# Forward pass of a hybrid attention, recurrent and mixture-of-experts network

A Trainium2 kernel in Tile, and a series of changes to it. Each change is traced through the code, then its result is given.

The first block interleaves three generators, `rwkv`, `attention` and `modulate`, through `turns`; later parts run a convolutional feed-forward block, two attention branches (`moba`, `diff`) and routed experts. Many weights arrive by DMA in a ring of `raw` slots, and `piece` splits them on the Scalar and Vector engines (GpSimd in place of Vector for pieces named in `rest`) into a high and a low F32R part for matmuls that accumulate in PSUM. PSUM tiles come from two tags, "ps" through `pt()` and "acc" through `at()`. The experts run in groups of `EG` = 4: `gather` picks up to `CAP` = 32 tokens per expert with one-hot matmuls, `times` and `hidden` compute, and `way_back` with `down` adds the result to `x`. Semaphores follow from tracked reads and writes of tiles; `hold` and `tc.issue_after` add a few further edges.

## The inputs

The reference program's inputs, by name, type and shape:

~~~text
x: float32 [1, 256, 1024]
mem: float32 [1, 256, 1024]
rel_bias: float32 [32, 6]
mix_norm_g: float32 [1, 1024]
w_in: float32 [1, 1024, 2176]
w_in_vres: float32 [0, 1024, 16]
attn_q_norm: float32 [1, 64]
attn_k_norm: float32 [1, 64]
attn_sinks: float32 [1, 6]
rwkv_mu: float32 [1, 1280]
rwkv_mu_vres: float32 [0, 16]
rwkv_w0: float32 [1, 384]
rwkv_w2: float32 [1, 32, 384]
rwkv_a0: float32 [1, 384]
rwkv_a2: float32 [1, 32, 384]
rwkv_v0: float32 [0, 384]
rwkv_v2: float32 [0, 16, 384]
rwkv_g2: float32 [1, 64, 384]
rwkv_k_k: float32 [1, 384]
rwkv_k_a: float32 [1, 384]
rwkv_r_k: float32 [1, 6, 64]
rwkv_ln_w: float32 [1, 384]
rwkv_ln_b: float32 [1, 384]
mem_norm_g: float32 [1, 1024]
w_mem_kv: float32 [1, 1024, 512]
mem_q_norm: float32 [1, 64]
mem_k_norm: float32 [1, 64]
w_out: float32 [1, 1024, 1024]
ffn_norm_g: float32 [1, 1024]
w_up: float32 [1, 1024, 5632]
conv_w: float32 [1, 3, 5632]
conv_b: float32 [1, 5632]
w_down: float32 [1, 2816, 1024]
c_2: float32 [1, 1024]
w_ada_2: float32 [1, 1024, 6144]
b_ada_2: float32 [1, 6144]
norm1_g_2: float32 [1, 1024]
w_in_2: float32 [1, 1024, 5120]
lambda_q1_2: float32 [1, 64]
lambda_k1_2: float32 [1, 64]
lambda_q2_2: float32 [1, 64]
lambda_k2_2: float32 [1, 64]
diff_subln_g_2: float32 [1, 128]
w_proj_moba_2: float32 [1, 512, 1024]
w_proj_diff_2: float32 [1, 512, 1024]
w_out_2: float32 [1, 1024, 1024]
norm2_g_2: float32 [1, 1024]
w_group_2: float32 [1, 1024, 4]
b_group_2: float32 [1, 4]
w_expert_2: float32 [1, 1024, 32]
b_expert_2: float32 [1, 32]
w_gate_2: float32 [1, 32, 1024, 512]
w_up_2: float32 [1, 32, 1024, 512]
w_down_2: float32 [1, 32, 512, 1024]
final_g_2: float32 [1024]
~~~

## The kernel

This version passes the check below. Parts that the changes do not touch are left out, as marked.

~~~python
import math
from contextlib import ExitStack
import numpy as np
import concourse.bass as bass
import concourse.tile as tile
from concourse import mybir
F32 = mybir.dt.float32
F32R = mybir.dt.float32r
BF = mybir.dt.bfloat16
I32 = mybir.dt.int32
U32 = mybir.dt.uint32
AF = mybir.ActivationFunctionType
OP = mybir.AluOpType
AX = mybir.AxisListType
PS = bass.MemoryType.PSUM
T = 256
D = 1024
NE = 32
CAP = 32
EG = 4
OC = 64
NMORE = 9
NRAW = 6
NHIS = 4
NEAR = 3
RW = 3
AW = 2
MW = 4
XTB = 4
M0 = 1
GPA = "aa"
SEQ = "PMMMPMMMPMMDGMMDGDDGDDDBGBD"
SQ = 1
E4 = 3
EA = 1
# ... lines 36 to 38 left out
FB = 22
LAM_INIT = 0.8 - 0.6 * math.exp(-0.3 * 0)
HEADS = [0, 2, 4, 1, 3, 5]
def _layout(parts):
    at, n = {}, 0
    for name, w in parts:
        at[name] = (n, n + w)
        n += w
    return at, n
MPAR, NMPAR = _layout([("relb", 6), ("w2", 384), ("lw", 384)])
PAR, NPAR = _layout([
# ... lines 50 to 53 left out
MCST, NMCST = _layout([("tri", 256), ("gmask", 512), ("lev", 384), ("sel", 2), ("hot", 383)])
CST, NCST = _layout([
    ("ident", 128), ("cos", 128), ("sin", 128), ("before", 128),
    ("ones", 128), ("slots", OC), ("i32", 32), ("rows", 2), ("own", EG), ("tok", T),
    ("causal", 128), ("i8", 8),
])
def consts_of_shapes():
    a, am = np.zeros((128, NCST), np.float32), np.zeros((128, NMCST), np.float32)
    def put(name, v):
        z, (lo, hi) = (a, CST[name]) if name in CST else (am, MCST[name])
        v = np.asarray(v, np.float32)
        z[:v.shape[0], lo:hi] = v.reshape(v.shape[0], hi - lo)
# ... lines 66 to 70 left out
    def tri(tt):
        return dec * (((s <= m) & (s > tt)).astype(np.float64) - ((s > m) & (s <= tt)))
# ... lines 73 to 76 left out
    for n in (1, 2, 4, 8, 16, 32):
# ... lines 78 to 80 left out
        levs.append(np.tile(k.T if n == 1 else k, (2, 1)))
# ... lines 82 to 110 left out
def pack_params(p):
    a, am = np.zeros((128, NPAR), np.float32), np.zeros((128, NMPAR), np.float32)
    def put(name, v, rows=128):
        z, (lo, hi) = (a, PAR[name]) if name in PAR else (am, MPAR[name])
        z[:rows, lo:hi] = np.asarray(v).reshape(rows, hi - lo)
    def cols(v):
        return np.asarray(v).reshape(-1, 128).T
    put("mix_g", cols(p["mix_norm_g"]))
# ... lines 119 to 129 left out
    for name, key in (("gq", "attn_q_norm"), ("gk", "attn_k_norm"), ("mgq", "mem_q_norm"), ("mgk", "mem_k_norm")):
        put(name, np.tile(np.asarray(p[key]).reshape(-1), 2))
# ... lines 132 to 146 left out
def body(tc, I, O, dbg=None):
    nc = tc.nc
    dbg = dbg or {}
    with ExitStack() as ctx:
        _body(ctx, tc, nc, I, O, dbg)
def _body(ctx, tc, nc, I, O, dbg):
    V, A, P, SY, G = nc.vector, nc.scalar, nc.tensor, nc.sync, nc.gpsimd
    def pool(stack, name, bufs=1, **kw):
        if kw.get("space") != bass.MemoryType.DRAM:
            kw["reuse_waits"] = "tile"
        return stack.enter_context(tc.tile_pool(name=name, bufs=bufs, **kw))
# ... lines 158 to 165 left out
    kept = keep.tile([128, nk], F32, name="kept")
# ... lines 167 to 169 left out
    x = pool(stx, "xs").tile([128, 2, D], F32, name="x")
# ... lines 171 to 177 left out
    raws = [keep.tile([128, 2048], F32, name=f"raw{i}") for i in range(NRAW)]
    ring = {"raw": list(raws), "hi": [hip.tile([128, 2048], F32R, name=f"hi{i}") for i in range(NHIS)]}
    def slot(k):
        ring[k].append(ring[k].pop(0))
        return ring[k][-1]
    mixc = {}
    def C(name):
        z, (lo, hi) = (cst, CST[name]) if name in CST else (mixc["c"], MCST[name])
        return z[:, lo:hi]
    def R(name, n=None):
        z, (lo, hi) = (par, PAR[name]) if name in PAR else (mixc["p"], MPAR[name])
        return z[:, lo:hi] if n is None else z[:, lo + n:lo + n + 1]
    ident, ones = C("ident"), C("ones")
    turn = {"bank": False, "row": 0, "load": None}
    def row():
        turn["row"] += 1
        return part[f"row{turn['row'] % 3}"]
    def broadcast_row(src, name):
        z = row()
        with tc.issue_after(turn["load"]):
            SY.dma_start(z, src.to_broadcast([128, D]))
        return z
    def dump(name, ap):
        if name in dbg:
            SY.dma_start(dbg[name], ap)
    def pt(name="pt"):
        return psm.tile([128, 512], F32, name=name, tag="ps")
    def at(name="at"):
        return acc.tile([128, 512], F32, name=name, tag="acc")
    def rsqrt(y, v, n, scale=1.0):
        w, u = (small.tile([128, n], F32, name=k, tag=f"{k}{n}") for k in ("rs_w", "rs_u"))
# ... lines 209 to 216 left out
    def squares(ssq, src, n):
        for t in range(2):
            junk = small.tile([128, 512], F32, name="junk", tag="junk", bufs=2)
            z = src[:, t, n * 512:n * 512 + 512]
            if n and t and SQ:
                V.scalar_tensor_tensor(junk, z, 1.0, z, op0=OP.mult, op1=OP.mult, accum_out=ssq[:, n, t:t + 1])
            else:
                A.activation(junk, z, AF.Square, accum_out=ssq[:, n, t:t + 1])
    def square_sums():
        return small.tile([128, 2, 2], F32, name="ssq", tag="ssq")
    def token_rstd(src, ssq):
# ... lines 228 to 231 left out
        ms = small.tile([128, 2], F32, name="ms", tag="ms")
        V.scalar_tensor_tensor(ms, ssq[:, 0, :], D * 1e-6, ssq[:, 1, :], op0=OP.add, op1=OP.add)
        r = small.tile([128, 2], F32, name="rstd", tag="rstd")
        rsqrt(r, ms, 2, math.sqrt(D))
        return r
    def transposed_split(pl, tmp, src, gain, bias, name, j0=0):
        hi = pl.tile([128, 8, T], F32R, name=name + "h", tag="xTh")
        lo = pl.tile([128, 8, T], F32R, name=name + "l", tag="xTl")
# ... lines 240 to 251 left out
    def chunks(z):
        return [z[:, k, :] for k in range(z.shape[1])]
    def split_scaled(pl, src, gain, bias, hi, lo):
# ... lines 255 to 257 left out
        else:
            f = pl.tile([128, T], F32, name="sps", tag="sps", bufs=2)
# ... lines 260 to 262 left out
    def norm_xT(pl, src, gain, bias, name, ssq=None):
        with ExitStack() as st:
            tmp = pool(st, "norm_" + name)
            r = token_rstd(src, ssq)
            xn = src if name == "m" else tmp.tile([128, 2, D], F32, name=name + "n", tag="xn")
# ... lines 268 to 275 left out
    def hold(later, ins):
        tc.add_manual_dep(later, ins.name, mybir.DependencyInfo(mybir.DependencyClass.Sync, mybir.DependencyReason.DATA),
                          reason="memory is short before")
    def piece(srcs, J, behind=None, rest=(), first=0):
        w = sum(s.shape[-1] for s in srcs)
        out, n = [], max(1, 1024 // w)
        m = 2048 // (n * w) * n
        for i0 in range(first, J, m):
            i1 = min(J, i0 + m)
            rv = slot("raw")[:, :(i1 - i0) * w].rearrange("p (j f) -> p j f", f=w)
            c = 0
            for s in srcs:
                turn["load"] = SY.dma_start(rv[:, :, c:c + s.shape[-1]], s[:, i0:i1, :]).ins
                if behind is not None:
                    hold(turn["load"], behind)
                c += s.shape[-1]
            for j0 in range(i0, i1, n):
                k = min(n, i1 - j0)
                hl = slot("hi")
                hv, lv = (z[:, :k * w].rearrange("p (j f) -> p j f", j=k) for z in (hl[:, :1024], hl[:, 1024:]))
                rh = rv[:, j0 - i0:j0 - i0 + k, :]
                A.activation(hv, rh, AF.Copy)
                (G if j0 in rest else V).tensor_tensor(lv, rh, hv.bitcast(F32), op=OP.subtract)
                out.append((j0, k, hv, lv))
        return out
    def raw_piece(src, J, w):
        out, m = [], 2048 // w
        for i0 in range(0, J, m):
            rv = slot("raw").rearrange("p (j f) -> p j f", f=w)
            SY.dma_start(rv, src(i0, i0 + m))
            out += [rv[:, j, :] for j in range(m)]
        return out
    def cols(w, a, b):
        return w.rearrange("(j p) n -> p j n", p=128)[:, :, a:b]
    def token_major(xs, ws, w, off=0, start=True, stop=True, dst=None):
        dst = dst or [at() for _ in range(2)]
        for i in range(len(ws)):
            for t in range(2):
                tile_major(xs, ws, w, dst, t, i, i + 1, off, start, stop)
        return dst
# ... lines 316 to 343 left out
    def head_rstd(pl, src, n, tag):
        sq = pl.tile([128, n * 64], F32, name="hsq", tag="hsq", bufs=2)
        A.activation(sq, src, AF.Square)
        ss = small.tile([128, n], F32, name="hss", tag=f"hss{n}")
        V.tensor_reduce(ss, sq.rearrange("p (h d) -> p h d", d=64), axis=AX.X, op=OP.add)
        V.tensor_scalar(ss, ss, 1.0 / 64, 1e-6, op0=OP.mult, op1=OP.add)
        r = small.tile([128, n], F32, name=tag, tag=tag)
        rsqrt(r, ss, n)
        return r
    def heads(ap, d=64):
        return ap.rearrange("p (h d) -> p h d", d=d)
    def pairs(ap):
        return ap.rearrange("p (c h d) -> p c h d", h=2, d=64)
    def half(h):
        return slice(64 * (h % 2), 64 * (h % 2) + 64)
    def bcast(ap, n):
        return ap[:, :, None].to_broadcast([ap.shape[0], ap.shape[1], n])
    mix = ExitStack()
    mp = pool(mix, "mix")
    cat_h, cat_l = [None] * 8, [None] * 8
    def cat_chunks(pl, name, which):
        h = pl.tile([128, len(which), T], F32R, name=name + "h")
        l = pl.tile([128, len(which), T], F32R, name=name + "l")
        for i, ch in enumerate(which):
            cat_h[ch], cat_l[ch] = h[:, i, :], l[:, i, :]
    def split_to_cat(src, ch):
        A.activation(cat_h[ch], src, AF.Copy)
        V.tensor_tensor(cat_l[ch], src, cat_h[ch].bitcast(F32), op=OP.subtract)
    cat_chunks(mp, "cat", (0, 1, 2, 6, 7))
    w_in = I["w_in"][0]
    SH = mp.tile([128, 10, T], F32, name="SH")
    ast = ExitStack()
    ap_ = pool(ast, "attn")
    qn = ap_.tile([128, 2, 384], F32, name="qn")
    kn = ap_.tile([128, 2, 2, 2, 64], F32, name="kn")
    va = ap_.tile([128, 2, 128], F32, name="va")
    qmn = ap_.tile([128, 2, 256], F32, name="qmn")
# ... lines 381 to 384 left out
    mkn = ap_.tile([128, 2, 256], F32, name="mkn")
    gqk = ap_.tile([128, 2], F32, name="gqk")
# ... lines 387 to 390 left out
    ada_d = drams.tile([1, 6 * D], F32, name="ada_d")
    lo = ks["row1"][0]
    stage = [kept[:, a:a + 2048] for a in (lo, lo + 2048)] + raws[5:]
    def modulate():
        ca, k = part["ca"], 0
        A.activation(ca, R("c"), AF.Silu)
        for i in range(3):
# ... lines 398 to 412 left out
            m = small.tile([128, 512], F32, name="ada", tag="junk", bufs=2)
# ... lines 414 to 416 left out
    omu = pp.tile([128, 10], F32, name="omu")
# ... lines 418 to 431 left out
    for k, nm, n in (("c", "mconsts", NMCST), ("p", "mpars", NMPAR)):
        mixc[k] = mp.tile([128, n], F32, name=nm)
# ... lines 434 to 449 left out
    def rwkv():
        lay, _ = _layout([("XTf", 1536), ("gv", 768), ("VT", 768), ("BT", 768), ("sc", 4), ("ha0", 4), ("oka", 4), ("hka", 4)])
        spare = {k: part["spare"][:, a:b] for k, (a, b) in lay.items()}
        LT = rp.tile([33, T], F32, name="LT")
        V.memset(LT[32:33, :], 1.0)
        A.activation(LT[0:32, :], SH[0:32, 9, :], AF.Tanh)
        sg = tp.tile([128, 2, 384], F32, name="sg")
# ... lines 457 to 475 left out
        def head_sums(src):
            p = pt()
            for t in range(2):
                for c in range(3):
                    P.matmul(p[:, (t * 3 + c) * 2:(t * 3 + c) * 2 + 2], src[:, c, t * 128:(t + 1) * 128], C("sel"),
                             start=True, stop=True)
            return p[:, :12]
        def expand(src12):
            e = tp.tile([128, 2, 384], F32, name="e12", tag="e12", bufs=1)
            for t in range(2):
                A.activation(heads(e[:, t, :]), bcast(src12[:, t * 6:t * 6 + 6], 64), AF.Copy)
            return e
        def spread(e, c):
            p = pt()
            for t in range(2):
                P.transpose(p[:, t * 128:(t + 1) * 128], e[:, t, c * 128:(c + 1) * 128], ident)
            return p[:, :T]
        yield
        rk = rp.tile([128, 3, T], F32, name="rk")
# ... lines 495 to 497 left out
        s12 = small.tile([128, 12], F32, name="s12")
        V.tensor_scalar(s12, head_sums(sq), 1e-24, None, op0=OP.max)
        r12 = small.tile([128, 12], F32, name="r12")
# ... lines 501 to 503 left out
        def tt(ap):
            return ap.rearrange("p (t s) -> p t s", t=2)
        gm = C("gmask")
        lev = C("lev").rearrange("p (n s) -> p n s", s=64)
        lo, hi = slice(0, 64), slice(64, 128)
        def lv(n, b=slice(0, 128)):
            return lev[b, n:n + 1, :].to_broadcast([b.stop - b.start, 4, 64])
        def xt(nm, n=1):
            return tp.tile([128, n, 4, 64], F32, name=nm, tag=nm, bufs=XTB)
        def bank():
            turn["bank"] = not turn["bank"]
            return at() if turn["bank"] else pt()
        def quad(p, n):
            return p[:, n * 256:n * 256 + 256].rearrange("p (k s) -> p k s", k=4)
        def mm4(pv, lhs, rhs):
            for k in range(4):
                for b in (lo, hi):
                    turn["mm"] = P.matmul(pv[b, k, :], lhs(b, k), rhs[b, k, :], start=True, stop=True).ins
            return pv
        def times_x(LI, XX):
            return mm4(quad(bank(), 0), lambda b, k: LI[b, k, b], XX[:, 1])
        def next_x(Z, XX):
            p, z = bank(), xt("X", 2)
            mm4(quad(p, 0), lambda b, k: Z[b, k, :], XX[:, 0])
            mm4(quad(p, 1), lambda b, k: XX[b, 0, k, :], Z)
            A.activation(z, p.rearrange("p (i k s) -> p i k s", i=2, k=4), AF.Copy)
            return z
        Gt = rp.tile([128, 12, 384], F32, name="Gt")
        XTf = spare["XTf"].rearrange("p (u n) -> p u n", u=12)
        AR1 = rp.tile([128, 3, 2, 128], F32, name="AR1")
        VT = spare["VT"].rearrange("p (t n) -> p t n", t=2)
        BT = spare["BT"].rearrange("p (t n) -> p t n", t=2)
        sc = spare["sc"][:, :3]
        st_ = []
        for c in range(3):
            f = slice(c * 128, (c + 1) * 128)
            Pp = tp.tile([128, 2, 2, 128], F32, name="Pp", bufs=2)
            Pi = tp.tile([128, 2, 128], F32, name="Pi", bufs=2)
# ... lines 542 to 547 left out
            av = tp.tile([128, T], F32, name="av", bufs=2)
# ... lines 549 to 556 left out
            kkn = tp.tile([128, T], F32, name="kkn", bufs=2)
            V.scalar_tensor_tensor(kkn, kv_[:, c, :], R("k_k", c), spread(e12, c), op0=OP.mult, op1=OP.mult)
            AR = tp.tile([128, 2, 2, 128], F32, name="AR", bufs=2)
            V.scalar_tensor_tensor(AR[:, :, 0, :], tt(kkn), -1.0, Pp[:, :, 0, :], op0=OP.mult, op1=OP.mult)
            V.tensor_tensor(AR[:, :, 1, :], tt(rv_[:, c, :]), Pp[:, :, 1, :], op=OP.mult)
            kp = tp.tile([128, T], F32, name="kp", bufs=2)
# ... lines 563 to 570 left out
            Bh = tp.tile([128, 2, 128], F32, name="Bh", bufs=2)
            Kh = tp.tile([128, 2, 128], F32, name="Kh", bufs=2)
# ... lines 573 to 591 left out
            LI = tp.tile([128, 4, 128], F32, name="LI", bufs=3)
# ... lines 593 to 603 left out
            XX = xt("X", 2)
# ... lines 605 to 607 left out
            for k in range(4):
                for b in (lo, hi):
                    P.matmul(pv[b, k, :], XX[b, 0, k, :], ident[b, b], start=True, stop=True)
            A.activation(XX[:, 1], pv, AF.Copy)
            st_.append([LI, XX])
            yield
        for n in range(1, 6):
            Z = []
            for LI, XX in st_:
                Z.append(xt("Z")[:, 0])
                V.tensor_tensor(Z[-1], times_x(LI, XX), lv(n), op=OP.mult)
            yield
            for c in range(3):
                st_[c][1] = next_x(Z[c], st_[c][1])
                if n == NEAR and c == 0:
                    rw["near"] = turn["mm"]
            yield
        for c, (LI, XX) in enumerate(st_):
            V.memset(XTf[hi, c * 4:c * 4 + 4, lo], 0.0)
            pv = quad(bank(), 0)
            for k in range(4):
                P.matmul(pv[hi, k, :], LI[lo, k, hi], XX[lo, 1, k, :], start=True, stop=True)
            E = xt("Z")[:, 0]
            V.tensor_copy(E[hi], pv[hi])
            for b in (lo, hi):
                A.activation(XTf[b, c * 4:c * 4 + 4, b], XX[b, 0], AF.Copy)
            pv = quad(bank(), 0)
            for k in range(4):
                P.matmul(pv[lo, k, :], E[hi, k, :], XX[hi, 0, k, :], start=True, stop=True)
            V.tensor_copy(XTf[lo, c * 4:c * 4 + 4, hi], pv[lo])
        yield
        b12 = small.tile([128, 12], F32, name="b12")
        V.tensor_copy(b12, head_sums(rk))
        e12 = expand(b12)
        bon = rp.tile([128, 3, T], F32, name="bon")
        for c in range(3):
            V.tensor_tensor(bon[:, c, :], vv_[:, c, :], spread(e12, c), op=OP.mult)
        def unit(hd, t):
            return (hd // 2) * 4 + (hd % 2) * 2 + t
        cat_chunks(lp, "catr", (3, 4, 5))
        ST = lp.tile([128, 3, 64], F32, name="ST")
        Yn = lp.tile([128, 2, 384], F32, name="Yn")
        for t in range(2):
            RS = lp.tile([128, 384], F32, name="RS", tag="RS", bufs=2)
            yield
            for hh in range(2):
                p = at()
                for c in range(3):
                    hd, g = 2 * c + hh, slice(c * 64, c * 64 + 64)
                    P.matmul(p[:, g], Gt[:, unit(hd, t), 128:256], VT[:, t, hd * 64:hd * 64 + 64],
                             start=True, stop=t == 0)
                    if t:
                        P.matmul(p[:, g], AR1[half(hd), c, 0, :], ST[half(hd), c, :], start=False, stop=True)
                V.tensor_copy(pairs(RS)[:, :, hh, :], heads(p[:, :192]))
            p = at()
            for hd in range(6):
                f = slice(hd * 64, hd * 64 + 64)
                P.matmul(p[:, f], XTf[:, unit(hd, t), :], RS[:, f], start=True, stop=True)
            yield
            U = lp.tile([128, 384], F32, name="U", tag="U", bufs=2)
            V.tensor_copy(U, p[:, :384])
            if t == 0:
                p = at()
                for hd in range(6):
                    f = slice(hd * 64, hd * 64 + 64)
                    d = p[half(hd), (hd // 2) * 64:(hd // 2) * 64 + 64]
                    P.matmul(d, BT[:, 0, f], U[:, f], start=True, stop=False)
                    P.matmul(d, BT[:, 1, f], VT[:, 0, f], start=False, stop=True)
                for c in range(3):
                    V.tensor_scalar(ST[:, c, :], p[:, c * 64:(c + 1) * 64], sc[:, c:c + 1], None, op0=OP.mult)
            yield
            s6 = small.tile([128, 3, 2], F32, name="s6")
            yv = pairs(Yn[:, t, :])
            for hh in range(2):
                p = at()
                for c in range(3):
                    hd, g = 2 * c + hh, slice(c * 64, c * 64 + 64)
                    u, f = unit(hd, t), slice(hd * 64, hd * 64 + 64)
                    P.matmul(p[:, g], Gt[:, u, 256:384], VT[:, t, f], start=True, stop=False)
                    P.matmul(p[:, g], Gt[:, u, 0:128], U[:, f], start=False, stop=t == 0)
                    if t:
                        P.matmul(p[:, g], AR1[half(hd), c, 1, :], ST[half(hd), c, :], start=False, stop=True)
                V.tensor_reduce(s6[:, :, hh], heads(p[:, :192]), axis=AX.X, op=OP.add)
                V.tensor_scalar(s6[:, :, hh], s6[:, :, hh], 1.0 / 64, None, op0=OP.mult)
                V.tensor_tensor(yv[:, :, hh, :], heads(p[:, :192]), bcast(s6[:, :, hh], 64), op=OP.subtract)
            yield
            q6 = lp.tile([128, 384], F32, name="q6", tag="q6", bufs=2)
            A.activation(q6, Yn[:, t, :], AF.Square)
            v6 = small.tile([128, 6], F32, name="v6")
            V.tensor_reduce(v6, heads(q6), axis=AX.X, op=OP.add)
            V.tensor_scalar(v6, v6, 1.0 / 64, 64e-5, op0=OP.mult, op1=OP.add)
            r6 = small.tile([128, 6], F32, name="r6")
            rsqrt(r6, v6, 6)
            V.tensor_tensor(heads(Yn[:, t, :]), heads(Yn[:, t, :]), bcast(r6, 64), op=OP.mult)
        for c in range(3):
            p = pt()
            for t in range(2):
                P.transpose(p[:, t * 128:(t + 1) * 128], Yn[:, t, c * 128:(c + 1) * 128], ident)
            yb = lp.tile([128, T], F32, name="yb", tag="yb", bufs=2)
            A.activation(yb, p[:, :T], AF.Identity, scale=R("ln_w", c), bias=R("ln_b", c))
# ... lines 708 to 710 left out
    def transpose_to(dst, src, nch, scale=None):
        for c0 in range(0, nch, 2):
# ... lines 713 to 715 left out
            for k in range(n):
                for t in range(2):
                    P.transpose(pv[:, k, t * 128:(t + 1) * 128],
                                src[t][:, (c0 + k) * 128:(c0 + k + 1) * 128], ident)
            A.activation(dst[:, c0:c0 + n, :], pv[:, :n, :], AF.Copy, scale=1.0 if scale is None else scale)
    def scale_rows(S, n, r):
        for h in range(n):
            if h < E2:
                A.activation(S[:, h, :], S[:, h, :], AF.Copy, scale=r[:, h:h + 1])
            else:
                V.tensor_scalar(S[:, h, :], S[:, h, :], r[:, h:h + 1], None, op0=OP.mult)
    def attention():
        bias_line = drams.tile([6, 383], F32, name="bias_line")
        p = pt()
        P.matmul(p[:6, :383], R("relb")[:33, :], C("hot")[:33, :], start=True, stop=True)
        line = pp.tile([6, 383], F32, name="line")
# ... lines 732 to 734 left out
        skew = drams.tile([6, 128 * 384], F32, name="skew")
# ... lines 736 to 747 left out
        PT = []
        for t in range(2):
            K = 128 * (t + 1)
            S = free[f"S{t}"].rearrange("p (h k) -> p h k", h=6)
# ... lines 752 to 760 left out
            m = small.tile([128, 6], F32, name="m6")
            V.tensor_reduce(m, S, axis=AX.X, op=OP.max)
            V.tensor_tensor(m, m, R("sinks"), op=OP.max)
            nm = small.tile([128, 6], F32, name="nm6")
            V.tensor_scalar(nm, m, -1.0, None, op0=OP.mult)
            su = small.tile([128, 6], F32, name="su6")
            for h in range(6):
                A.activation(S[:, h, :], S[:, h, :], AF.Exp, bias=nm[:, h:h + 1], accum_out=su[:, h:h + 1])
            sk = small.tile([128, 6], F32, name="sk6")
# ... lines 770 to 797 left out
        for c in range(2):
            p2 = at()
            for hh in range(2):
                h = 2 * c + hh
                b = half(h)
                S = free["S1"][:, hh * 512:hh * 512 + 512].rearrange("p (t k) -> p t k", t=2)
# ... lines 804 to 807 left out
                nm = small.tile([128, 2], F32, name="nm2")
                V.tensor_reduce(nm, pv, axis=AX.X, op=OP.max, negate=True)
                su = small.tile([128, 2], F32, name="su2")
# ... lines 811 to 825 left out
            split_to_cat(p2[:, :T], 6 + c)
    rgen = rwkv()
    mgen, agen = modulate(), attention()
    next(agen)
    for _ in range(EA):
        next(rgen)
        next(mgen)
    mem = pp.tile([128, 2, D], F32, name="mem")
    SY.dma_start(mem, I["mem"][0].rearrange("(t p) d -> p t d", p=128))
    ms_ = norm_xT(pp, mem, R("mem_g"), None, "m")
    for _ in range(E4 - EA):
        next(rgen)
        for _ in range(2):
            next(mgen)
    ws = piece([cols(I["w_mem_kv"][0], 0, 512)], 8)
    for t, p in enumerate(token_major(ms_, ws, 512)):
        A.activation(mv[:, t, :], p[:, 256:], AF.Copy)
        r = head_rstd(pp, p[:, :256], 4, "mkr")
        V.tensor_tensor(heads(mkn[:, t, :]), heads(p[:, :256]), bcast(r, 64), op=OP.mult)
        for _ in range(2):
            next(mgen)
    prst.close()
    def turns(*gens):
        gens = [[g, n, 0] for g, n in gens]
        while gens:
            for q in list(gens):
                for _ in range(q[1]):
                    if next(q[0], gens) is gens:
                        gens.remove(q)
                        break
    lst = ExitStack()
    lp = pool(lst, "rwl")
    turns((rgen, RW), (agen, AW), (mgen, MW))
    ring["raw"] = raws[5:] + raws[:5]
    ssq = square_sums()
    for n in range(2):
        ws = piece([cols(I["w_out"][0], n * 512, n * 512 + 512)], 8, behind=rw["near"])
        for t, p in enumerate(token_major((cat_h, cat_l), [ws[0], ws[3], ws[1], ws[2]], 512)):
            V.tensor_tensor(x[:, t, n * 512:n * 512 + 512], p, x[:, t, n * 512:n * 512 + 512], op=OP.add)
# ... lines 865 to 877 left out
    act_h = fp.tile([128, FB, T], F32R, name="act_h")
    act_l = fp.tile([128, FB, T], F32R, name="act_l")
    w_up, w_down = I["w_up"][0], I["w_down"][0]
    cw = R("conv_w").rearrange("p (i f) -> p i f", i=3)
    def conv(p, f):
        u = fp.tile([128, T], F32, name="conv", tag="conv", bufs=4)
        A.activation(u, p[:, :T], AF.Identity, scale=cw[:, 2, f:f + 1], bias=R("conv_b", f))
        V.scalar_tensor_tensor(u[:, 1:], p[:, :T - 1], cw[:, 1, f:f + 1], u[:, 1:], op0=OP.mult, op1=OP.add)
        V.scalar_tensor_tensor(u[:, 2:], p[:, :T - 2], cw[:, 0, f:f + 1], u[:, 2:], op0=OP.mult, op1=OP.add)
        return u
    for i in range(FB // 2):
        ws = piece([cols(w_up, 256 * i, 256 * i + 256), cols(w_up, 2816 + 256 * i, 2816 + 256 * i + 256)], 8)
        ps = [p[:, k * T:(k + 1) * T] for p in feature_major(xs, ws, 4, alloc=pt, each=2)
              for k in range(2)]
        for k in range(2):
            f = 2 * i + k
            g, v = conv(ps[k], f), conv(ps[2 + k], FB + f)
            A.activation(g, g, AF.Silu)
            V.tensor_tensor(v, g, v, op=OP.mult)
# ... lines 897 to 901 left out
    def mod_row(k, name):
        rows[name] = broadcast_row(ada_d[:, k * D:(k + 1) * D], name)
    def by_j(z):
        return z.rearrange("p (k j) -> p j k", j=8)
    def modulation():
# ... lines 907 to 919 left out
        sw = fp.tile([128, 8, 40], F32, name="sw")
        V.tensor_tensor(sw, wr, m1[:, 16:24, None].to_broadcast([128, 8, 40]), op=OP.mult)
        swr = fp.tile([128, 40], F32, name="swr")
# ... lines 923 to 929 left out
        z, sw = row(), fp.tile([128, D], F32, name="shift")
# ... lines 931 to 959 left out
    lj = ip.tile([128, 2, 64], F32, name="lj")
# ... lines 961 to 972 left out
    o_h = [ip.tile([128, 4, T], F32R, name=f"o_h{i}") for i in range(2)]
    o_l = [ip.tile([128, 4, T], F32R, name=f"o_l{i}") for i in range(2)]
    tm = [ip.tile([128, 8, T], F32, name=f"tm{i}") for i in range(2)]
# ... lines 976 to 978 left out
    def rope_T(c0, scale, name, tag):
        ws = piece([cols(w_in2, c0, c0 + 512)], 8)
        dst = bp.tile([128, 4, T], F32, name=name, tag=tag, bufs=2)
        ro = []
        for t, p in enumerate(token_major(xs, ws, 512)):
            r1 = bp.tile([128, 512], F32, name="r1", tag="r1", bufs=2)
            r2 = bp.tile([128, 8, 2, 32], F32, name="r2", tag="r2", bufs=2)
# ... lines 986 to 994 left out
    def values(c0, name):
        ws = piece([cols(w_in2, c0, c0 + 512)], 8)
        dst = bp.tile([128, 2, 512], F32, name=name, tag="vals", bufs=2)
        for t, p in enumerate(token_major(xs, ws, 512)):
            A.activation(dst[:, t, :], p, AF.Copy)
        return dst
    causal = C("causal")
    def scores(qT, kT, hs, t, su):
# ... lines 1003 to 1010 left out
        nm = small.tile([128, n], F32, name="nm", tag=f"nm{n}")
        V.tensor_reduce(nm, pv[:, :n, :], axis=AX.X, op=OP.max, negate=True)
        S = bp.tile([128, n, K], F32, name="S", tag="S", bufs=4)
# ... lines 1014 to 1016 left out
    def probs_T(dst, S, n, t):
        blocks = [(k, kt) for k in range(n) for kt in range(t + 1)]
        p = pt()
        pv = p.rearrange("p (b q) -> p b q", q=128)
        for i, (k, kt) in enumerate(blocks):
            P.transpose(pv[:, i, :], S[:, k, kt * 128:(kt + 1) * 128], ident)
        A.activation(dst.rearrange("p h k q -> p (h k) q"), pv[:, :len(blocks), :], AF.Copy)
    def moba(qT, kT, vm):
        PT0, PT1 = {}, {}
        for hh in range(2):
            hs = [hh, hh + 2, hh + 4, hh + 6]
            su = small.tile([128, 4], F32, name="su4")
            S = scores(qT, kT, hs, 0, su)
            V.reciprocal(su, su)
            scale_rows(S, 4, su)
            d = bp.tile([128, 4, 1, 128], F32, name="PT0", tag="PT", bufs=7)
# ... lines 1033 to 1036 left out
            for a in range(2):
                su = small.tile([128, 2], F32, name="su2b")
                S = scores(qT, kT, hs[2 * a:2 * a + 2], 1, su)
                V.reciprocal(su, su)
                scale_rows(S, 2, su)
                d = bp.tile([128, 2, 2, 128], F32, name="PT1", tag="PT", bufs=7)
# ... lines 1043 to 1058 left out
    def proj_d(z):
        z.append(rope_T(1536, 0.125, "qdT", "qT2"))
        yield
        z.append(rope_T(2048, None, "kdT", "kT2"))
        yield
        z.append(values(2560, "vd"))
        yield
    def diff(qT, kT, vd):
        for t in range(2):
            K, n = 128 * (t + 1), 4 // (t + 1)
            po = at()
            for h0 in range(0, 4, n):
                S, sus = [], []
                for comp in range(2):
                    su = small.tile([128, n], F32, name="sud", tag=f"sud{n}")
# ... lines 1074 to 1082 left out
                d = bp.tile([128, n, t + 1, 128], F32, name="ATd", tag="PT", bufs=7)
# ... lines 1084 to 1089 left out
            sq = bp.tile([128, 512], F32, name="osq", tag="r1", bufs=2)
            A.activation(sq, po, AF.Square)
            v4 = small.tile([128, 4], F32, name="v4")
            V.tensor_reduce(v4, heads(sq, 128), axis=AX.X, op=OP.add)
            V.tensor_scalar(v4, v4, 1.0 / 128, 1e-6, op0=OP.mult, op1=OP.add)
            r4 = small.tile([128, 4], F32, name="r4")
            rsqrt(r4, v4, 4)
            on = bp.tile([128, 512], F32, name="on", tag="r2", bufs=2)
# ... lines 1098 to 1117 left out
    def project(i, nm):
        for m in range(2):
            ws = piece([I[nm][0].rearrange("(j p) n -> p j n", p=128)[:, :, m * 512:m * 512 + 512]], 4)
            for k, p in enumerate(feature_major((chunks(o_h[i]), chunks(o_l[i])), ws, 4, alloc=PA, each=2)):
                z = tm[i][:, m * 4 + 2 * k:m * 4 + 2 * k + 2, :]
                V.scalar_tensor_tensor(z, z, 1.0, p.rearrange("p (k t) -> p k t", k=2), op0=OP.add, op1=OP.mult)
            yield
    GA, PA = ({"a": at, "p": pt}[k] for k in GPA)
# ... lines 1126 to 1139 left out
    mh = mgp.tile([128, 8, T], F32R, name="mh")
    ml = mgp.tile([128, 8, T], F32R, name="ml")
# ... lines 1142 to 1149 left out
    xa = pool(xast, "xa").tile([128, 2, D], F32, name="xa")
    xut = pool(mst, "xu").tile([128, 2, D], F32, name="xu")
    xaT = mgp.tile([128, 8, T], F32, name="xaT")
    lgp = [pt() for _ in range(2)]
    def logits(n, t):
        p, ts = pt(), slice(t * 128, (t + 1) * 128)
        pv = p.rearrange("p (j t) -> p j t", j=4)
        for k in range(4):
            P.transpose(pv[:, k, :], xut[:, t, (4 * n + k) * 128:(4 * n + k + 1) * 128], ident)
        A.activation(xaT[:, 4 * n:4 * n + 4, ts], pv, AF.Copy)
        for j in range(4 * n, 4 * n + 4):
            turn["lg"] = P.matmul(lgp[t][:, :40], xaT[:, j, ts], wr[:, j, :], start=j == 0, stop=j == 7).ins
    def added(n, t, p, ssq):
        f = slice(n * 512, n * 512 + 512)
        y = ip.tile([128, 512], F32, name="yo", tag="yo", bufs=2)
        V.tensor_tensor(y, p, g1[:, f], op=OP.mult)
        V.tensor_tensor(x[:, t, f], y, x[:, t, f], op=OP.add)
        V.tensor_tensor(xut[:, t, f], x[:, t, f], a2[:, f], op=OP.mult)
        A.activation(y, x[:, t, f], AF.Square, accum_out=ssq[:, n, t:t + 1])
    ssq, mhl = square_sums(), (chunks(mh), chunks(ml))
    ws = piece([cols(I["w_out_2"][0], 0, 512)], 8)
    for t, p in enumerate(token_major(mhl, ws, 512)):
        added(0, t, p, ssq)
    ws = piece([cols(I["w_out_2"][0], 512, D)], 8)
    ps = [at() for _ in range(2)]
    tile_major(mhl, ws, 512, ps, 0, 0, 4)
    added(1, 0, ps[0], ssq)
    tile_major(mhl, ws, 512, ps, 1, 0, 2)
    logits(0, 0)
    logits(0, 1)
    tile_major(mhl, ws, 512, ps, 1, 2, 4)
    logits(1, 0)
    added(1, 1, ps[1], ssq)
    logits(1, 1)
    ahead = turn["load"]
    g2 = broadcast_row(ada_d[:, 5 * D:], "g2")
    dump("x2", x)
    if dbg.get("stop") == "blk2":
        return
    def overflow(op, rk1, val, xa, g2, x):
        wg, wu, wd = I["w_gate_2"][0], I["w_up_2"][0], I["w_down_2"][0]
        shift = op.tile([128, D], F32, name="shift")
        SY.dma_start(shift, ada_d[:, 3 * D:4 * D].to_broadcast([128, D]))
        for t in range(2):
            V.tensor_tensor(xa[:, t].rearrange("p (j k) -> p j k", j=8),
                            xa[:, t].rearrange("p (j k) -> p j k", j=8), by_j(shift), op=OP.add)
        cur = op.tile([128, 1], F32, name="cur")
        for rnd in range(-(-(T - CAP) // OC)):
            V.memset(cur, 0.0)
            with tc.For_i(0, NE, 1) as e:
                sel = op.tile([128, NE], F32, name="sel")
                V.tensor_scalar(sel, C("i32"), cur, None, op0=OP.is_equal)
                V.tensor_scalar(cur, cur, 1.0, None, op0=OP.add)
                sb = sel[:, None, :].to_broadcast([128, 2, NE])
                rs = op.tile([128, 2, NE], F32, name="rs")
                V.tensor_tensor(rs, rk1, sb, op=OP.mult)
                rke = op.tile([128, 2], F32, name="rke")
                V.tensor_reduce(rke, rs, axis=AX.X, op=OP.add)
                V.tensor_scalar(rke, rke, -float(CAP + OC * rnd), None, op0=OP.add)
                ve = op.tile([128, 2, 2], F32, name="ve")
                V.tensor_tensor(rs, val, sb, op=OP.mult)
                V.tensor_reduce(ve[:, :, 0], rs, axis=AX.X, op=OP.add)
                V.tensor_copy(ve[:, :, 1], C("rows"))
                oh = op.tile([128, 2, OC], F32, name="oh")
                for t in range(2):
                    V.tensor_scalar(oh[:, t, :], C("slots"), rke[:, t:t + 1], None, op0=OP.is_equal)
                p = pt()
                for t in range(2):
                    P.matmul(p[:OC, 0:2], oh[:, t, :], ve[:, t, :], start=t == 0, stop=t == 1)
                iv = op.tile([OC, 2], F32, name="iv")
                V.tensor_copy(iv, p[:OC, 0:2])
                back = op.tile([OC, T], F32, name="back")
                V.tensor_scalar(back, C("tok")[:OC, :], iv[:, 1:2], None, op0=OP.is_equal)
                xg = op.tile([128, 8, OC], F32, name="xg")
# ... lines 1224 to 1228 left out
                gu = op.tile([OC, 2, 4, 128], F32, name="gu")
# ... lines 1230 to 1241 left out
                hT = op.tile([128, 4, OC], F32, name="hT")
# ... lines 1243 to 1246 left out
                os_ = op.tile([OC, D], F32, name="os")
# ... lines 1248 to 1261 left out
    rk1 = ep.tile([128, 2, NE], F32, name="rk1")
    val = ep.tile([128, 2, NE], F32, name="val")
# ... lines 1264 to 1267 left out
    def tl(shape, name, dt=F32):
        return tp2.tile([128, *shape], dt, name=name)
    def over(ap, n):
        return ap.to_broadcast([*ap.shape[:-1], n])
# ... lines 1272 to 1304 left out
    P.matmul(p[:, 32:64], C("before"), mem01[:, 1, :], start=True, stop=False)
    P.matmul(p[:, 32:64], ones, mem01[:, 0, :], start=False, stop=True)
    V.scalar_tensor_tensor(rk1, p[:, :64].rearrange("p (t e) -> p t e", t=2), 1.0, mem01, op0=OP.add, op1=OP.mult)
    dump("routed", x)
# ... lines 1309 to 1311 left out
    ring["raw"] = ([kept[:, a:a + 2048] for a in (lo, lo + 2048)] + ring["raw"]
                   + [ep.tile([128, 2048], F32, name=f"eraw{i}") for i in range(NMORE)] + [kept[:, lo - 2048:lo]])
    wg, wu, wd = I["w_gate_2"][0], I["w_up_2"][0], I["w_down_2"][0]
    slots = C("slots")[:, :CAP]
    EC = EG * CAP
    def quarter(e):
        return slice(e * CAP, e * CAP + CAP)
    def gather(g):
        OH = ep.tile([128, 2, EG, CAP], F32, name="OH", tag="OH", bufs=2)
        XG = ep.tile([128, 8, EC], F32, name="XG", tag="XG", bufs=2)
        for t in range(2):
            turn["oh"] = V.tensor_tensor(
                OH[:, t], slots[:, None, :].to_broadcast([128, EG, CAP]),
                rk1[:, t, EG * g:EG * g + EG][:, :, None].to_broadcast([128, EG, CAP]), op=OP.is_equal).ins
        for jj in range(2):
            rows_ = ep.tile([128, 4, 128], F32, name="rows", tag="h", bufs=2)
            js = slice(jj * 4, jj * 4 + 4)
            p = pt()
            for t in range(2):
                P.matmul(p, OH[:, t].rearrange("p e s -> p (e s)"), xa[:, t, jj * 512:jj * 512 + 512],
                         start=t == 0, stop=t == 1)
            V.tensor_tensor(rows_, p.rearrange("p (j k) -> p j k", j=4), sh2[:, js, :], op=OP.add)
            p = pt()
            pv = p.rearrange("p (j s) -> p j s", j=4)
            for j in range(4):
                P.transpose(pv[:, j, :], rows_[:, j, :], ident)
            A.activation(XG[:, js, :], pv, AF.Copy)
        return OH, XG
    def way_back(g, OH):
        back = ep.tile([128, T], F32R, name="back", tag="back", bufs=2)
        iv = ep.tile([128, 1], F32, name="iv", tag="iv", bufs=2)
        p = pt()
        for t in range(2):
            P.transpose(p[:, t * 128:(t + 1) * 128], OH[:, t].rearrange("p e s -> p (e s)"), ident)
        A.activation(back, p[:, :T], AF.Copy)
        p = pt()
        for t in range(2):
            P.matmul(p[:, :EG], OH[:, t].rearrange("p e s -> p (e s)"), val[:, t, EG * g:EG * g + EG],
                     start=t == 0, stop=t == 1)
        w4 = ep.tile([128, EG], F32, name="w4", tag="w4", bufs=2)
        V.tensor_tensor(w4, p[:, :EG], C("own"), op=OP.mult)
        V.tensor_reduce(iv, w4, axis=AX.X, op=OP.add)
        return back, iv
    def load(w, e, k0, n, k, d):
        rv = slot("raw")[:, :n * d].rearrange("p (j f) -> p j f", f=d)
        with tc.issue_after(ahead):
            SY.dma_start(rv, w[e].rearrange("(p j) f -> p j f", j=k)[:, k0:k0 + n, :])
        return rv
    def times(p, XG, w, g, half):
        ws = [load(w, EG * g + e, 4 * half, 4, 8, 512) for e in range(EG)]
        for j in range(4):
            for e in range(EG):
                jj = 4 * half + j
                P.matmul(p[quarter(e), :], XG[:, jj, quarter(e)], ws[e][:, j, :], start=jj == 0, stop=jj == 7)
    def hidden(pg, pu):
        h = ep.tile([128, 512], F32, name="h", tag="h", bufs=2)
        A.activation(h, pg, AF.Silu)
        V.tensor_tensor(h, h, pu, op=OP.mult)
        p = pt()
        pv = p.rearrange("p (q s) -> p q s", q=4)
        hv = h.rearrange("p (f q) -> p q f", q=4)
        for q in range(4):
            P.transpose(pv[:, q, :], hv[:, q, :], ident)
        hT = ep.tile([128, 4, EC], F32, name="hT", tag="hT", bufs=2)
        A.activation(hT, pv, AF.Copy)
        return hT
    def down(g, hT, back, iv):
# ... lines 1379 to 1394 left out
        for n in range(2):
            f = slice(n * 512, n * 512 + 512)
            y = ep.tile([128, 512], F32, name="ye", tag="ye", bufs=2)
            yh, yl = (ep.tile([128, 512], F32R, name=k, tag=k, bufs=2) for k in ("yh", "yl"))
# ... lines 1399 to 1401 left out
            for t in range(2):
# ... lines 1403 to 1405 left out
                V.tensor_tensor(x[:, t, f], p, x[:, t, f], op=OP.add)
    def rest_of_routing():
        def softmax(z, m, pick, name):
            ez, su = tl((2, z.shape[-1]), name + "e"), tl((2, 1), name + "s")
            V.tensor_tensor(ez, z, over(m, z.shape[-1]), op=OP.subtract)
            A.activation(ez, ez, AF.Exp)
            V.tensor_reduce(su, ez, axis=AX.X, op=OP.add)
            V.reciprocal(su, su)
            w = tl((2, pick.shape[-1]), name + "w")
            V.tensor_tensor(w, pick, over(m, pick.shape[-1]), op=OP.subtract)
            A.activation(w, w, AF.Exp)
            V.tensor_tensor(w, w, over(su, pick.shape[-1]), op=OP.mult)
            return w
        gw = softmax(lg[:, :, 0:4], mx[:, :, 0:1], mx[:, :, 0:1], "g")
        ew = softmax(ei, emx[:, :, 0:1], emx[:, :, 0:2], "e")
        es = tl((2, 1), "es")
        V.tensor_tensor(es, ew[:, :, 0:1], ew[:, :, 1:2], op=OP.add)
        V.reciprocal(es, es)
        V.tensor_tensor(es, es, gw, op=OP.mult)
        V.tensor_tensor(wts, ew, over(es, 2), op=OP.mult)
        for t in range(2):
            V.tensor_scalar(val[:, t], s12[:, t, 0, :], wts[:, t, 0:1], None, op0=OP.mult)
            V.scalar_tensor_tensor(val[:, t], s12[:, t, 1, :], wts[:, t, 1:2], val[:, t], op0=OP.mult, op1=OP.add)
        p = pt()
        for t in range(2):
            P.matmul(p[:, 0:32], ones, mem01[:, t, :], start=t == 0, stop=t == 1)
        most = tl((1,), "most")
        V.tensor_reduce(most, p[:, 0:32], axis=AX.X, op=OP.max)
        V.tensor_copy(most_i, most)
        rst.close()
    NG = NE // EG
    OH, XG = gather(0)
    behind = None
    for g in range(NG):
        pg, pu = at("pg"), at("pu")
        times(pg, XG, wg, g, 0)
        if g == 0:
            with tc.issue_after(turn["oh"]):
                rest_of_routing()
        if behind:
            hT = hidden(*behind[1])
        times(pg, XG, wg, g, 1)
        if behind:
            down(behind[0], hT, *behind[2])
        times(pu, XG, wu, g, 0)
        home = way_back(g, OH)
        XG_ = XG
        if g + 1 < NG:
            OH, XG = gather(g + 1)
        times(pu, XG_, wu, g, 1)
        behind = g, (pg, pu), home
    down(behind[0], hidden(*behind[1]), *behind[2])
    fg = part["row1"]
    SY.dma_start(fg, I["final_g_2"][None, :].to_broadcast([128, D]))
    def finish(pl):
        ssq, y = square_sums(), {}
        for n in range(2):
            f = slice(n * 512, n * 512 + 512)
            for t in range(2):
                y[t, n] = pl.tile([128, 512], F32, name="y", tag="y", bufs=4)
# ... lines 1466 to 1468 left out
        for n in range(2):
            for t in range(2):
                if t:
                    A.activation(y[t, n], y[t, n], AF.Copy, scale=r[:, t:t + 1])
                else:
                    V.tensor_scalar(y[t, n], y[t, n], r[:, t:t + 1], None, op0=OP.mult)
                (A if t else SY).dma_start(O["out"][0, t * 128:(t + 1) * 128, n * 512:n * 512 + 512], y[t, n])
# ... lines 1476 to 1487 left out
_INS = ["x", "mem", "w_in", "w_mem_kv", "w_out", "w_up", "w_down", "w_ada_2", "b_ada_2", "w_in_2", "w_proj_moba_2",
        "w_proj_diff_2", "w_out_2", "norm2_g_2", "w_group_2", "w_expert_2", "w_gate_2", "w_up_2", "w_down_2",
        "final_g_2"]
def arrays_of(inputs):
    a = {n: np.ascontiguousarray(inputs[n]) for n in _INS}
    a["consts"], a["mconsts"] = consts_of_shapes()
    a["pars"], a["mpars"] = pack_params(inputs)
    return a
def kernel(**inputs):
# ... lines 1497 to 1500 left out
    I = {n: nc.dram_tensor(f"in_{n}_dram", a.shape, mybir.dt.from_np(a.dtype), kind="ExternalInput").ap()
         for n, a in arrays.items()}
    out = nc.dram_tensor("out_0_dram", (1, T, D), F32, kind="ExternalOutput").ap()
# ... lines 1504 to 1508 left out
~~~

## The check

Each version is built for the chip and then run in the instruction-level simulator with its race detector on. The run must end, and the outputs must be finite and agree with the reference within bounds. A version can fail by a data race (a PSUM bank conflict among them), a semaphore race, a deadlock, NaN or inf, wrong values, a read of memory that it has not written, or a refusal by the build. The simulator fills memory that was never written with NaN and refuses most reads of bytes that still belong to an earlier tile. Tile gives a tile its slot at its first write; tiles of one tag take their slots in the order in which the code first writes them, while other ready work may be reordered; a deadlock over slots is found when the kernel is built.

## Change 1, to the kernel above

This one passes the check and is taken as given; some later changes start from it.

~~~diff
--- before.py
+++ after.py
@@ -24,8 +24,9 @@
 NHIS = 4
 NEAR = 3
 RW = 3
-AW = 2
+AW = 3
 MW = 4
+OW = 2
 XTB = 4
 M0 = 1
 GPA = "aa"
@@ -636,6 +637,7 @@
                 P.matmul(pv[lo, k, :], E[hi, k, :], XX[hi, 0, k, :], start=True, stop=True)
             V.tensor_copy(XTf[lo, c * 4:c * 4 + 4, hi], pv[lo])
         yield
+        rw["levels"] = True
         b12 = small.tile([128, 12], F32, name="b12")
         V.tensor_copy(b12, head_sums(rk))
         e12 = expand(b12)
@@ -647,6 +649,20 @@
         cat_chunks(lp, "catr", (3, 4, 5))
         ST = lp.tile([128, 3, 64], F32, name="ST")
         Yn = lp.tile([128, 2, 384], F32, name="Yn")
+        feats = [slice(hd * 64, hd * 64 + 64) for hd in range(6)]
+        def with_v(t, k, stop=False):
+            ps = [pt()] if t == 0 else [pt(), pt()]
+            z = [ps[0][:, f] if t == 0 else ps[hd % 2][:, hd // 2 * 64:hd // 2 * 64 + 64] for hd, f in enumerate(feats)]
+            for hd, f in enumerate(feats):
+                P.matmul(z[hd], Gt[:, unit(hd, t), k * 128:k * 128 + 128], VT[:, t, f], start=hd < len(ps),
+                         stop=stop and hd >= 6 - len(ps))
+            return [(heads(p[:, :384]), slice(0, 6)) for p in ps] if t == 0 else [
+                (heads(p[:, :192]), slice(h, 6, 2)) for h, p in enumerate(ps)], z
+        def with_state(z, k, stop):
+            for hd in range(6):
+                P.matmul(z[hd], AR1[half(hd), hd // 2, k, :], ST[half(hd), hd // 2, :], start=False,
+                         stop=stop and hd >= 4)
+        pr, py = with_v(0, 1, True), None
         for t in range(2):
             RS = lp.tile([128, 384], F32, name="RS", tag="RS", bufs=2)
             yield
@@ -855,13 +871,49 @@
                         break
     lst = ExitStack()
     lp = pool(lst, "rwl")
-    turns((rgen, RW), (agen, AW), (mgen, MW))
-    ring["raw"] = raws[5:] + raws[:5]
+    wo = {}
+    def attended():
+        yield from agen
+        rw["attended"] = True
+    def modulated():
+        yield from mgen
+        rw["modulated"] = True
+    def w_out():
+        while not all(k in rw for k in ("attended", "modulated", "levels")):
+            yield
+        ring["raw"] = raws[5:] + raws[:5]
+        rv = {}
+        for j in (0, 2, 6, 4):
+            z = slot("raw").rearrange("p (j f) -> p j f", f=D)
+            turn["load"] = SY.dma_start(z, cols(I["w_out"][0], 0, D)[:, j:j + 2, :]).ins
+            rv[j], rv[j + 1] = z[:, 0, :], z[:, 1, :]
+        for t in range(2):
+            for n in range(2):
+                wo[t, n] = at()
+        def add(j):
+            hl = slot("hi")
+            hv, lv = hl[:, :1024], hl[:, 1024:]
+            A.activation(hv, rv[j], AF.Copy)
+            V.tensor_tensor(lv, rv[j], hv.bitcast(F32), op=OP.subtract)
+            for t in range(2):
+                ts = slice(t * 128, (t + 1) * 128)
+                for n in range(2):
+                    d, f = wo[t, n], slice(n * 512, n * 512 + 512)
+                    P.matmul(d, cat_h[j][:, ts], hv[:, f], start=j == 0, stop=False)
+                    P.matmul(d, cat_h[j][:, ts], lv[:, f], start=False, stop=False)
+                    P.matmul(d, cat_l[j][:, ts], hv[:, f], start=False, stop=j == 5)
+        wo["add"] = add
+        for j in (0, 1, 2, 6, 7):
+            add(j)
+            yield
+    turns((rgen, RW), (attended(), AW), (modulated(), MW), (w_out(), OW))
+    for j in (3, 4, 5):
+        wo["add"](j)
     ssq = square_sums()
     for n in range(2):
-        ws = piece([cols(I["w_out"][0], n * 512, n * 512 + 512)], 8, behind=rw["near"])
-        for t, p in enumerate(token_major((cat_h, cat_l), [ws[0], ws[3], ws[1], ws[2]], 512)):
-            V.tensor_tensor(x[:, t, n * 512:n * 512 + 512], p, x[:, t, n * 512:n * 512 + 512], op=OP.add)
+        f = slice(n * 512, n * 512 + 512)
+        for t in range(2):
+            V.tensor_tensor(x[:, t, f], wo[t, n], x[:, t, f], op=OP.add)
         squares(ssq, x, n)
     lst.close()
     rst.close()
~~~

## Change 2, on top of change 1

~~~diff
--- before.py
+++ after.py
@@ -651,61 +651,49 @@
         Yn = lp.tile([128, 2, 384], F32, name="Yn")
         feats = [slice(hd * 64, hd * 64 + 64) for hd in range(6)]
         def with_v(t, k, stop=False):
-            ps = [pt()] if t == 0 else [pt(), pt()]
-            z = [ps[0][:, f] if t == 0 else ps[hd % 2][:, hd // 2 * 64:hd // 2 * 64 + 64] for hd, f in enumerate(feats)]
+            p = pt()
             for hd, f in enumerate(feats):
-                P.matmul(z[hd], Gt[:, unit(hd, t), k * 128:k * 128 + 128], VT[:, t, f], start=hd < len(ps),
-                         stop=stop and hd >= 6 - len(ps))
-            return [(heads(p[:, :384]), slice(0, 6)) for p in ps] if t == 0 else [
-                (heads(p[:, :192]), slice(h, 6, 2)) for h, p in enumerate(ps)], z
-        def with_state(z, k, stop):
-            for hd in range(6):
-                P.matmul(z[hd], AR1[half(hd), hd // 2, k, :], ST[half(hd), hd // 2, :], start=False,
-                         stop=stop and hd >= 4)
+                P.matmul(p[:, f], Gt[:, unit(hd, t), k * 128:k * 128 + 128], VT[:, t, f], start=hd == 0,
+                         stop=stop and hd == 5)
+            return p
+        def with_state(p, k, stop):
+            for hd, f in enumerate(feats):
+                P.matmul(p[:, f], AR1[half(hd), hd // 2, k, :], ST[half(hd), hd // 2, :], start=False,
+                         stop=stop and hd == 5)
         pr, py = with_v(0, 1, True), None
         for t in range(2):
             RS = lp.tile([128, 384], F32, name="RS", tag="RS", bufs=2)
             yield
-            for hh in range(2):
-                p = at()
+            if t:
+                with_state(pr, 0, True)
+            V.tensor_copy(RS, pr[:, :384])
+            pu = pt()
+            for hd, f in enumerate(feats):
+                P.matmul(pu[:, f], XTf[:, unit(hd, t), :], RS[:, f], start=True, stop=True)
+            py = with_v(t, 2)
+            yield
+            U = lp.tile([128, 384], F32, name="U", tag="U", bufs=2)
+            V.tensor_copy(U, pu[:, :384])
+            if t == 0:
+                p = pt()
                 for c in range(3):
-                    hd, g = 2 * c + hh, slice(c * 64, c * 64 + 64)
-                    P.matmul(p[:, g], Gt[:, unit(hd, t), 128:256], VT[:, t, hd * 64:hd * 64 + 64],
-                             start=True, stop=t == 0)
-                    if t:
-                        P.matmul(p[:, g], AR1[half(hd), c, 0, :], ST[half(hd), c, :], start=False, stop=True)
-                V.tensor_copy(pairs(RS)[:, :, hh, :], heads(p[:, :192]))
-            p = at()
-            for hd in range(6):
-                f = slice(hd * 64, hd * 64 + 64)
-                P.matmul(p[:, f], XTf[:, unit(hd, t), :], RS[:, f], start=True, stop=True)
-            yield
-            U = lp.tile([128, 384], F32, name="U", tag="U", bufs=2)
-            V.tensor_copy(U, p[:, :384])
-            if t == 0:
-                p = at()
-                for hd in range(6):
-                    f = slice(hd * 64, hd * 64 + 64)
-                    d = p[half(hd), (hd // 2) * 64:(hd // 2) * 64 + 64]
-                    P.matmul(d, BT[:, 0, f], U[:, f], start=True, stop=False)
-                    P.matmul(d, BT[:, 1, f], VT[:, 0, f], start=False, stop=True)
+                    for k in range(2):
+                        for hd in (2 * c, 2 * c + 1):
+                            f = feats[hd]
+                            P.matmul(p[half(hd), c * 64:c * 64 + 64], BT[:, k, f], (VT[:, 0, f] if k else U[:, f]),
+                                     start=k == 0, stop=k == 1)
                 for c in range(3):
                     V.tensor_scalar(ST[:, c, :], p[:, c * 64:(c + 1) * 64], sc[:, c:c + 1], None, op0=OP.mult)
-            yield
-            s6 = small.tile([128, 3, 2], F32, name="s6")
-            yv = pairs(Yn[:, t, :])
-            for hh in range(2):
-                p = at()
-                for c in range(3):
-                    hd, g = 2 * c + hh, slice(c * 64, c * 64 + 64)
-                    u, f = unit(hd, t), slice(hd * 64, hd * 64 + 64)
-                    P.matmul(p[:, g], Gt[:, u, 256:384], VT[:, t, f], start=True, stop=False)
-                    P.matmul(p[:, g], Gt[:, u, 0:128], U[:, f], start=False, stop=t == 0)
-                    if t:
-                        P.matmul(p[:, g], AR1[half(hd), c, 1, :], ST[half(hd), c, :], start=False, stop=True)
-                V.tensor_reduce(s6[:, :, hh], heads(p[:, :192]), axis=AX.X, op=OP.add)
-                V.tensor_scalar(s6[:, :, hh], s6[:, :, hh], 1.0 / 64, None, op0=OP.mult)
-                V.tensor_tensor(yv[:, :, hh, :], heads(p[:, :192]), bcast(s6[:, :, hh], 64), op=OP.subtract)
+                pr = with_v(1, 1)
+            yield
+            if t:
+                with_state(py, 1, False)
+            for hd, f in enumerate(feats):
+                P.matmul(py[:, f], Gt[:, unit(hd, t), 0:128], U[:, f], start=False, stop=hd == 5)
+            s6 = small.tile([128, 6], F32, name="s6")
+            V.tensor_reduce(s6, heads(py[:, :384]), axis=AX.X, op=OP.add)
+            V.tensor_scalar(s6, s6, 1.0 / 64, None, op0=OP.mult)
+            V.tensor_tensor(heads(Yn[:, t, :]), heads(py[:, :384]), bcast(s6, 64), op=OP.subtract)
             yield
             q6 = lp.tile([128, 384], F32, name="q6", tag="q6", bufs=2)
             A.activation(q6, Yn[:, t, :], AF.Square)
~~~

The change rewrites the `rwkv` state loop on `pt()` tiles, with all six heads of `pr` and of `py` in one bank. Two things are to be checked: whether the `with_state` matmuls, which read alternating partition halves, may write one PSUM bank in succession, and whether the "ps" slots suffice for `pr`, `pu`, `py` and `p` in the order of their first writes.

At `t == 1`, `with_state(pr, 0, True)` writes six ranges `p[:, f]` of one tile, so one bank. Head 0 uses `half(0)` of `AR1` and `ST`, partitions 0 to 63; head 1 uses `half(1)`, partitions 64 to 127. The stationary operands thus lie in two row tiles of 64 rows, and both outputs cover 128 partitions, the same four quadrants. The Trainium skill's page "PSUM — Partial Sum Buffer" states that different row tiles cannot access one bank at the same time and that software must synchronise them. Disjoint columns do not help. Head 1 follows head 0 directly on PE, and no other engine touches `pr` between them, so no wait separates the two writes.

The "ps" tiles are first written as `pr`, `pu`, `py`, `p`, `pr`, `pu`, `py`. `RS` empties `pr`, `U` empties `pu`, `ST` empties `p`, `Yn` empties `py`, each needing only earlier tiles, so no slot circle forms. `with_state(py, 1, False)` repeats the fault, but later in the code. The race is met first on `pr`.

Verdict: it fails with a data race.

Result: the version failed with a data race.

~~~text
PsumBankConflict: PSUM bank conflict (core 0): PE WRITE(pt_2125) and the earlier PE WRITE(pt_2125) both use PSUM bank 6, partitions 0-31, and nothing orders them: the earlier instruction is PE instruction #1196 and engine PE is only synchronized with PE instructions through #1159. PSUM collision: two Tensor Engine matmuls from different row tiles (stationary operands at SBUF partitions 0 and 64, tiling mode 64x128) write the same PSUM bank quadrant (partitions 0-127 and 0-127) without ordering. The PE array runs different row tiles of one tiling mode concurrently; on trn2 this is NRT error 1004 (PSUM_COLLISION) at 4 or more fp32 columns per matmul and silently wrong sums at 1-2 columns. Order the two with a semaphore wait, or put them on different banks. (neuron-cc's scheduler fences such pairs, in a pass concourse does not run; Tile serializes the accesses to each PSUM bank.)
[cut]
~~~

## Change 3, on top of change 1

~~~diff
--- before.py
+++ after.py
@@ -666,46 +666,39 @@
         for t in range(2):
             RS = lp.tile([128, 384], F32, name="RS", tag="RS", bufs=2)
             yield
-            for hh in range(2):
-                p = at()
+            if t:
+                with_state(pr[1], 0, True)
+            for z, h in pr[0]:
+                V.tensor_copy(heads(RS)[:, h, :], z)
+            pu = pt()
+            for hd, f in enumerate(feats):
+                P.matmul(pu[:, f], XTf[:, unit(hd, t), :], RS[:, f], start=True, stop=True)
+            py = with_v(t, 2)
+            yield
+            U = lp.tile([128, 384], F32, name="U", tag="U", bufs=2)
+            V.tensor_copy(U, pu[:, :384])
+            if t == 0:
+                p = pt()
                 for c in range(3):
-                    hd, g = 2 * c + hh, slice(c * 64, c * 64 + 64)
-                    P.matmul(p[:, g], Gt[:, unit(hd, t), 128:256], VT[:, t, hd * 64:hd * 64 + 64],
-                             start=True, stop=t == 0)
-                    if t:
-                        P.matmul(p[:, g], AR1[half(hd), c, 0, :], ST[half(hd), c, :], start=False, stop=True)
-                V.tensor_copy(pairs(RS)[:, :, hh, :], heads(p[:, :192]))
-            p = at()
-            for hd in range(6):
-                f = slice(hd * 64, hd * 64 + 64)
-                P.matmul(p[:, f], XTf[:, unit(hd, t), :], RS[:, f], start=True, stop=True)
-            yield
-            U = lp.tile([128, 384], F32, name="U", tag="U", bufs=2)
-            V.tensor_copy(U, p[:, :384])
-            if t == 0:
-                p = at()
-                for hd in range(6):
-                    f = slice(hd * 64, hd * 64 + 64)
-                    d = p[half(hd), (hd // 2) * 64:(hd // 2) * 64 + 64]
-                    P.matmul(d, BT[:, 0, f], U[:, f], start=True, stop=False)
-                    P.matmul(d, BT[:, 1, f], VT[:, 0, f], start=False, stop=True)
+                    for k in range(2):
+                        for hd in (2 * c, 2 * c + 1):
+                            f = feats[hd]
+                            P.matmul(p[half(hd), c * 64:c * 64 + 64], BT[:, k, f], (VT[:, 0, f] if k else U[:, f]),
+                                     start=k == 0, stop=k == 1)
                 for c in range(3):
                     V.tensor_scalar(ST[:, c, :], p[:, c * 64:(c + 1) * 64], sc[:, c:c + 1], None, op0=OP.mult)
-            yield
-            s6 = small.tile([128, 3, 2], F32, name="s6")
-            yv = pairs(Yn[:, t, :])
-            for hh in range(2):
-                p = at()
-                for c in range(3):
-                    hd, g = 2 * c + hh, slice(c * 64, c * 64 + 64)
-                    u, f = unit(hd, t), slice(hd * 64, hd * 64 + 64)
-                    P.matmul(p[:, g], Gt[:, u, 256:384], VT[:, t, f], start=True, stop=False)
-                    P.matmul(p[:, g], Gt[:, u, 0:128], U[:, f], start=False, stop=t == 0)
-                    if t:
-                        P.matmul(p[:, g], AR1[half(hd), c, 1, :], ST[half(hd), c, :], start=False, stop=True)
-                V.tensor_reduce(s6[:, :, hh], heads(p[:, :192]), axis=AX.X, op=OP.add)
-                V.tensor_scalar(s6[:, :, hh], s6[:, :, hh], 1.0 / 64, None, op0=OP.mult)
-                V.tensor_tensor(yv[:, :, hh, :], heads(p[:, :192]), bcast(s6[:, :, hh], 64), op=OP.subtract)
+                pr = with_v(1, 1)
+            yield
+            if t:
+                with_state(py[1], 1, False)
+            for hd, f in enumerate(feats):
+                P.matmul(py[1][hd], Gt[:, unit(hd, t), 0:128], U[:, f], start=False, stop=hd >= (4 if t else 5))
+            s6 = small.tile([128, 6], F32, name="s6")
+            for z, h in py[0]:
+                V.tensor_reduce(s6[:, h], z, axis=AX.X, op=OP.add)
+            V.tensor_scalar(s6, s6, 1.0 / 64, None, op0=OP.mult)
+            for z, h in py[0]:
+                V.tensor_tensor(heads(Yn[:, t, :])[:, h, :], z, bcast(s6[:, h], 64), op=OP.subtract)
             yield
             q6 = lp.tile([128, 384], F32, name="q6", tag="q6", bufs=2)
             A.activation(q6, Yn[:, t, :], AF.Square)
~~~

The change rewrites the `rwkv` state loop on `pt()` tiles, with even and odd heads in separate banks for `t == 1`. Two things are to be checked: whether the "ps" slots suffice for `pr`, `pu`, `py` and `p` in the order of their first writes, and whether each bank receives `with_state` matmuls from only one partition half.

`logits(1, 0)` takes a `pt()` tile while both `lgp` tiles are unfinished, so "ps" has at least three slots. The first writes here are `pr` (one tile), `pu`, `py` (one), `p`, `pr` (two), `pu`, `py` (two). `RS` empties `pr`, `U` empties `pu`, `ST` empties `p`, `Yn` empties `py`. Each needs only earlier tiles: the second `pr` needs `ST` from `p`, and `py` needs `U` from `pu`. No release waits for a tile opened by a later call, and one call opens at most two tiles together, so the slots drain.

`with_state` runs only under `if t:`. There `z[hd]` lies in `ps[hd % 2]`, and `half(hd)` starts at `64 * (hd % 2)`: heads 0, 2, 4 read partitions 0 to 63 into one bank, heads 1, 3, 5 read 64 to 127 into the other. So no tile receives both halves. The matmuls with `Gt` use all 128 rows, and the old loop already mixed them with one half in one bank. `start=hd < len(ps)` clears each bank once, `stop` falls on heads 4 and 5, and `slice(h, 6, 2)` restores head order. In `p`, the two groups open together lie on partitions 0-63 and 64-127, different quadrants.

Verdict: it passes the check.

Result: the version passed the check.

## Change 4, to the kernel above

~~~diff
--- before.py
+++ after.py
@@ -1334,8 +1334,9 @@
             p = pt()
             pv = p.rearrange("p (j s) -> p j s", j=4)
             for j in range(4):
-                P.transpose(pv[:, j, :], rows_[:, j, :], ident)
-            A.activation(XG[:, js, :], pv, AF.Copy)
+                for t in range(2):
+                    P.matmul(pv[:, j, :], by_j(xa[:, t])[:, jj * 4 + j, :], OH[:, t], start=t == 0, stop=t == 1)
+            A.activation(XG[:, jj * 4:jj * 4 + 4, :], pv, AF.Copy)
         return OH, XG
     def way_back(g, OH):
         back = ep.tile([128, T], F32R, name="back", tag="back", bufs=2)
@@ -1440,8 +1441,7 @@
         pg, pu = at("pg"), at("pu")
         times(pg, XG, wg, g, 0)
         if g == 0:
-            with tc.issue_after(turn["oh"]):
-                rest_of_routing()
+            rest_of_routing()
         if behind:
             hT = hidden(*behind[1])
         times(pg, XG, wg, g, 1)
~~~

The change fills `XG` in `gather` by matmuls of `xa` with `OH` instead of transposes of `rows_`, and drops `issue_after` around `rest_of_routing`. Two things are to be checked: whether `by_j(xa[:, t])[:, jj * 4 + j, :]` selects the features that `times` pairs with the loaded weights, and whether `XG` carries the shift `sh2`.

`load` views `w[e]` as `"(p j) f -> p j f"` with 8 values of `j`, and `times` pairs chunk `jj` of `XG` with it: partition k of chunk J must hold feature 8k+J. The kernel above transposes columns 128J to 128J+127 of `xa` into chunk J, so column 128J+k holds feature 8k+J. `overflow` agrees: it adds `by_j(shift)` to the `"p (j k) -> p j k"` view of `xa`. The new operand applies `by_j` to `xa` itself and takes column 8k+J. For J = 0 and k = 1 that is column 8, which holds feature 64, and it meets weight row 8.

`sh2` is still added into `rows_`, but nothing reads `rows_` now; the new matmuls read only `xa` and `OH`. `XG` therefore lacks the shift too, a second fault. Neither stops the run, and both are in `XG` before `times` reads it, the wrong columns already in the matmul's operand.

Dropping `issue_after` removes ordering edges only; data dependencies stay tracked. Every group's `pg` and `pu` are wrong, and `down` adds the result to `x`.

Verdict: it gives wrong values.

Result: the version gave wrong values.

~~~text
output 0 (1, 256, 1024): relative error 1.340e+00 (under 2e-2 is asked for); farthest at (0, 160, 24): 66.70845031738281 for -46.61290740966797
~~~
